# A change to a kernel

A Trainium2 kernel in Tile. Each change is traced through the code before it is run; then its result is given, and at the end why.

## The inputs

From the reference program:

~~~python
D_MODEL = 1024
BATCH = 1
SEQ = 512
DEPTH = 2
CTX_LEN = 256
GRID_W = 64
N_EVEN = (DEPTH + 1) // 2
N_ODD = DEPTH // 2
DEEPNORM_ALPHA = (2.0 * DEPTH) ** 0.25
DEEPNORM_BETA = (8.0 * DEPTH) ** -0.25
LN_EPS = 1e-5
RMS_EPS = 1e-6
N_MOD = 9
D_FF = 2816
MACARON_WEIGHT = 0.5
GDN_HEADS = 4
GDN_HEAD_DIM = 128
GDN_WIDTH = GDN_HEADS * GDN_HEAD_DIM
GDN_CONV = 5
GDN_CHUNK = 64
CONV_CH = D_MODEL // 2
CONV_WIDTH = 31
EVEN_SPLITS = (3 * GDN_WIDTH, 4 * GDN_WIDTH, 4 * GDN_WIDTH + 4 * GDN_HEADS)
EVEN_IN = 4 * GDN_WIDTH + 4 * GDN_HEADS + 2 * CONV_CH
EVEN_OUT = GDN_WIDTH + CONV_CH
ATT_HEADS = 8
ATT_KV_HEADS = 2
ATT_GROUP = ATT_HEADS // ATT_KV_HEADS
ATT_HEAD_DIM = 128
ATT_BLOCK = 128
ROPE_THETA = 10000.0
ODD_IN = (ATT_HEADS + 2 * ATT_KV_HEADS) * ATT_HEAD_DIM
ODD_OUT = ATT_HEADS * ATT_HEAD_DIM
kernel_name = "hybrid_gdn_conformer_gqa_dit_block"
~~~

The reference program's inputs, by name, type and shape:

~~~text
x: float32 [1, 512, 1024]
c: float32 [1, 1024]
ctx: float32 [1, 256, 1024]
c_ctx: float32 [1024]
ada_w: float32 [2, 1024, 9216]
ada_b: float32 [2, 9216]
ln_g: float32 [2, 3, 1024]
ln_b: float32 [2, 3, 1024]
ffn_w_gu: float32 [2, 2, 1024, 5632]
ffn_w_down: float32 [2, 2, 2816, 1024]
even_w_in: float32 [1, 1024, 3088]
even_qkv_conv: float32 [1, 5, 1536]
gdn_a_log: float32 [1, 2, 4]
gdn_dt_bias: float32 [1, 2, 4]
gdn_out_norm: float32 [1, 128]
cf_dw_conv: float32 [1, 31, 512]
cf_dw_bias: float32 [1, 512]
cf_ln_g: float32 [1, 512]
cf_ln_b: float32 [1, 512]
even_w_out: float32 [1, 1024, 1024]
attn_w_in: float32 [1, 1024, 1536]
attn_q_norm: float32 [1, 128]
attn_k_norm: float32 [1, 128]
attn_w_out: float32 [1, 1024, 1024]
~~~

## The kernel

This version passes the check below. Parts that the changes do not touch are left out, as marked.

~~~python
import contextlib
import heapq
import math
import numpy as np
import concourse.bass as bass
import concourse.bacc as bacc
import concourse.tile as tile
from concourse import mybir
F32 = mybir.dt.float32
F32R = mybir.dt.float32r
I32 = mybir.dt.int32
AF = mybir.ActivationFunctionType
ALU = mybir.AluOpType
PSUM = bass.MemoryType.PSUM
DRAM = bass.MemoryType.DRAM
class Tile:
    def __init__(self, name, shape, dt, pool, tag):
        self.name, self.shape, self.dt, self.pool, self.tag = name, list(shape), dt, pool, tag
        self.first = self.last = self.made = self.slot = None
        self.left = 0
        self.seen = []
class View:
    __slots__ = ("tile", "ap", "how")
    def __init__(self, tile, ap, how=()):
        self.tile, self.ap, self.how = tile, ap, how
    @property
    def shape(self):
        return self.ap.shape
    @property
    def dtype(self):
        return self.ap.dtype
    def __getitem__(self, i):
        return View(self.tile, self.ap[i], self.how + (("__getitem__", (i,), {}),))
    def _do(self, f, *a, **k):
        return View(self.tile, getattr(self.ap, f)(*a, **k), self.how + ((f, a, k),))
    def rearrange(self, *a, **k):
        return self._do("rearrange", *a, **k)
    def bitcast(self, *a):
        return self._do("bitcast", *a)
    def to_broadcast(self, *a):
        return self._do("to_broadcast", *a)
    def real(self):
        v = self.tile.made
        for f, a, k in self.how:
            v = getattr(v, f)(*a, **k)
        return v
# ... lines 47 to 72 left out
    def __init__(self, prog, name):
        self.prog, self.name = prog, name
    def __getattr__(self, f):
        return lambda *a, **k: self.prog.record(self.name, f, a, k)
SILU, EXP = 1, 2
SETS = {AF.Silu: SILU, AF.Exp: EXP, AF.Tanh: SILU | EXP}
def cols(v):
    return math.prod(v.shape[1:])
class Program:
    LAT = 0.2
    SAME = {"tensor": 0.0, "vector": 0.127, "scalar": 0.15, "gpsimd": 0.107, "sync": 0.2}
    WINDOW = 3.413
    def __init__(self, slots):
        self.dry = bacc.Bacc("TRN2", target_bir_lowering=False, num_devices=1)
        self.slots = slots
        self.ops, self.tiles, self.bias, self.labels = [], [], 0, []
        for e in ("tensor", "vector", "scalar", "gpsimd", "sync"):
            setattr(self, e, Engine(self, e))
    def tile(self, shape, dt, name, pool, tag=None):
        name = f"{name}_{len(self.tiles)}"
        t = Tile(name, shape, dt, pool, tag)
        self.tiles.append(t)
        return View(t, self.dry.dram_tensor(name, list(shape), dt).ap())
    @contextlib.contextmanager
    def rank(self, n):
        old, self.bias = self.bias, self.bias + n
        yield
        self.bias = old
# ... lines 101 to 164 left out
    def order(self, look=30.0, reserve=1, ahead=30.0):
        ops = self.ops
        N = len(ops)
# ... lines 168 to 207 left out
        def fits(o):
# ... lines 209 to 211 left out
            for t in o.tiles:
                if t.tag and t.slot is None:
                    if not free[t.tag] or free[t.tag][0][0] > now:
                        return False
                    if t.first != frontier and frontier < t.first:
                        m = occ[t.tag][frontier:t.first].max()
                        if m + (reserve if o.eng == "sync" and t.tag in ("p4",) else 0) >= self.slots[t.tag]:
                            return False
            return True
        while done < N:
            moved = False
            for e in engines:
                if idle[e] > now:
                    continue
                s, r = soon[e], ready[e]
                while s and s[0][0] <= now:
                    n = heapq.heappop(s)[1]
                    heapq.heappush(r, (ops[n].pri, n))
                pick, aside, other = None, [], None
                tries = 0
                while r and tries < 60:
                    c = heapq.heappop(r)
                    o = ops[c[1]]
                    tries += 1
                    if not fits(o):
                        aside.append(c)
                        continue
                    if e == "scalar" and o.set and table and not o.set & table:
                        if other is None:
                            other = c
                            continue
                        aside.append(c)
                        continue
                    pick = c
                    break
                if other is not None:
                    if pick is None or pick[0] > other[0] + 250:
                        if pick is not None:
                            aside.append(pick)
                        pick = other
                    else:
                        aside.append(other)
                for c in aside:
                    heapq.heappush(r, c)
                if pick is None:
                    continue
                o = ops[pick[1]]
                moved = True
                cost = o.cost
                if e == "scalar" and o.set:
                    if table and not o.set & table:
                        cost += 1.28
                        table = o.set
                    else:
                        table = o.set & table if table else o.set
                for t in o.tiles:
                    if t.tag and t.slot is None:
                        t.slot = heapq.heappop(free[t.tag])[1]
                        if frontier < t.first:
                            occ[t.tag][frontier:t.first] += 1
                if e == "tensor":
                    while now >= edge:
                        warm = busy > 0.75 * self.WINDOW or warm and busy > 0.33 * self.WINDOW
                        busy, edge = 0.0, edge + self.WINDOW
                    if not warm:
# ... lines 277 to 279 left out
                o.at = len(seq)
                seq.append(o)
                idle[e] = now + cost
                o.end = now + cost
# ... lines 284 to 287 left out
                for t in o.tiles:
                    t.left -= 1
                    end_of[t] = max(end_of.get(t, 0.0), o.end)
                    if t.left == 0 and t.tag:
                        heapq.heappush(free[t.tag], (end_of[t] + self.LAT, t.slot))
                        occ[t.tag][frontier:t.last + 1] -= 1
                for u in users[o.n]:
                    q = ops[u]
                    q.wait -= 1
                    q.est = max(q.est, o.end + (self.SAME[o.eng] if q.eng == o.eng else self.LAT + 0.08 * (q.eng == "tensor")))
                    if not q.wait:
                        heapq.heappush(soon[q.eng], (q.est, u))
                if e == "tensor":
                    for x in lines:
                        while x[2] < len(x[1]) and ops[x[1][x[2]]].start is not None:
                            x[2] += 1
                while frontier < N and ops[frontier].start is not None:
                    frontier += 1
            if not moved:
                nxt = [idle[e] for e in engines if idle[e] > now]
                nxt += [soon[e][0][0] for e in engines if soon[e] and soon[e][0][0] > now]
                nxt += [x[0] for v in free.values() for x in v if x[0] > now]
                if not nxt:
                    raise ValueError(f"stuck at {frontier} of {N}: {ops[frontier].lab} {ops[frontier].f}")
                now = min(nxt)
        self.time = max(o.end for o in ops)
        return seq
    def emit(self, tc, pools, seq):
        nc = tc.nc
        real = lambda v: v.real() if isinstance(v, View) else v
        self.names = {}
        with tc.manual_schedule():
            for o in seq:
                for t in o.tiles:
                    if t.made is None:
                        k = {"tag": f"{t.tag}{t.slot}", "bufs": 1} if t.tag else {}
                        t.made = pools[t.pool].tile(t.shape, t.dt, name=t.name, **k)
                f = getattr(getattr(nc, o.eng), o.f)
                i = f(*[real(x) for x in o.a], **{k: real(x) for k, x in o.k.items()})
                self.names[o.n] = i.ins.name
CTX, LAT = 256, 512
NT = CTX + LAT
FF = 2816
NF = FF // 128
ALPHA = 4.0 ** 0.25
MAGIC = 1597463007.0
BIG = 1e30
C_ = (0, CTX, 1)
L_ = (CTX, LAT, 0)
L1 = (CTX, 256, 0)
L2 = (CTX + 256, 256, 0)
class Feat:
    def __init__(self, net, K, dt=F32, ctx=True):
        page = lambda s: net.page(dt).rearrange("p (s n) -> p s n", s=s)
        self.C = [page(4) for _ in range(K // 4)] if ctx else None
        self.L = [page(2) for _ in range(K // 2)]
        self.K = K
    def groups(self, c0, n):
        if c0 < CTX:
            return [(4 * i, t[:, :, c0:c0 + n]) for i, t in enumerate(self.C)]
        return [(2 * i, t[:, :, c0 - CTX:c0 - CTX + n]) for i, t in enumerate(self.L)]
    def at(self, k, c0, n):
        t, s = (self.C, 4) if c0 < CTX else (self.L, 2)
        c0 -= 0 if c0 < CTX else CTX
        return t[k // s][:, k % s, c0:c0 + n]
    def pages(self):
        return (self.C or []) + self.L
class Net:
    SLOTS = {"b": 8, "p4": 46, "cA": 3, "cB": 3, "gate": 3, "nwt": 3, "lnS": 6, "gt": 5, "inv": 2, "ms": 8, "kv": 2, "qv": 4, "st": 4, "mx": 8}
    def __init__(self, io, out):
        self.nc, self.io, self.out = Program(self.SLOTS), io, out
    def bank(self):
        return self.nc.tile([128, 512], F32, "b", "psum", "b")
    def page(self, dt=F32):
        return self.nc.tile([128, 1024], dt, "p4", "work", "p4")
    def small(self, shape, tag):
        return self.nc.tile(shape, F32, tag, "work", tag)
    def const(self, shape, name, dt=F32):
        return self.nc.tile(shape, dt, name, "const")
    def dram(self, shape, name):
        return self.nc.tile(shape, F32, name, "dram")
    def mm3(self, ps, a, b, start, stop):
        mm = self.nc.tensor.matmul
        mm(ps, a[0], b[0], start=start, stop=False)
        mm(ps, a[0], b[1], start=False, stop=False)
        mm(ps, a[1], b[0], start=False, stop=stop)
    def halves(self, src, hi, lo):
        self.nc.scalar.activation(hi, src, AF.Copy)
        self.nc.vector.tensor_tensor(lo, src, hi.bitcast(F32), op=ALU.subtract)
    def weight(self, src, n=128):
        raw = self.page()
        self.nc.sync.dma_start(raw.rearrange("p (k n) -> p k n", n=n), src)
        hi, lo = self.page(F32R), self.page(F32R)
        self.halves(raw, hi, lo)
        return hi.rearrange("p (k n) -> p k n", n=n), lo.rearrange("p (k n) -> p k n", n=n)
    def rows_to_cols(self, dst, parts):
        nc = self.nc
        tot = sum(p.shape[0] for p in parts)
        raw = self.page()[0:tot, 0:128]
        o = 0
        for p in parts:
            nc.sync.dma_start(raw[o:o + p.shape[0], :], p)
            o += p.shape[0]
        ps = self.bank()
        nc.tensor.transpose(ps[:, 0:tot], raw, self.ident[0:tot, 0:tot])
        nc.vector.tensor_copy(dst, ps[:, 0:tot])
    def setup(self):
        nc = self.nc
        self.cond = self.const([128, 8, 32], "cond")
        craw = self.page()[0:16, 0:128]
        nc.sync.dma_start(craw[0:8, :], self.io["c"].rearrange("o (k p) -> (o k) p", p=128))
        nc.sync.dma_start(craw[8:16, :], self.io["c_ctx"].rearrange("(k p) -> k p", p=128))
        self.ident = self.const([128, 128], "ident")
        nc.gpsimd.memset(self.ident, 0.0)
        nc.gpsimd.affine_select(self.ident, self.ident, compare_op=ALU.not_equal, fill=1.0, base=0, pattern=[[-1, 128]], channel_multiplier=1)
        nc.gpsimd.memset(self.cond, 0.0)
        ps = self.bank()
        nc.tensor.transpose(ps[:, 0:16], craw, self.ident[0:16, 0:16])
        nc.scalar.activation(self.cond[:, :, 0:2], ps[:, 0:16].rearrange("p (m k) -> p k m", m=2), AF.Silu)
        self.ones32 = self.const([128, 32], "ones32")
        nc.vector.memset(self.ones32, 1.0)
        self.sel = {}
        for T in (2, 4):
            self.sel[T] = s = self.const([128, T, 128], f"sel{T}")
            nc.vector.memset(s, 0.0)
            for q in range(4):
                nc.vector.memset(s[32 * q:32 * q + 1, q % T, :], 1.0)
        self.mods = [self.const([128, 2, 72], f"mods{l}") for l in range(2)]
        self.xa = Feat(self, 8)
    def new_x(self):
        self.xh, self.xl = Feat(self, 8, F32R), Feat(self, 8, F32R)
    def x_pair(self, k, c0, n):
        return self.xh.at(k, c0, n), self.xl.at(k, c0, n)
    def params(self):
        io = self.io
        self.adab = self.const([128, 2, 72], "adab")
        for l in range(2):
            self.rows_to_cols(self.adab[:, l, :], [io["ada_b"][l].rearrange("(r p) -> r p", p=128)])
        self.lngb = self.const([128, 96], "lngb")
        self.rows_to_cols(self.lngb, [io["ln_g"].rearrange("a b (r p) -> (a b r) p", p=128),
                                      io["ln_b"].rearrange("a b (r p) -> (a b r) p", p=128)])
        self.lnag = self.const([128, 96], "lnag")
        self.nc.vector.tensor_scalar(self.lnag, self.lngb, ALPHA, None, op0=ALU.mult)
    def load_x(self, tiles):
        nc = self.nc
        for t in tiles:
            raw = self.page()
            src = self.io["ctx"][0, 128 * t:128 * t + 128, :] if t < 2 else self.io["x"][0, 128 * (t - 2):128 * (t - 1), :]
            nc.sync.dma_start(raw, src)
            for h in range(2):
                ps = self.bank()
                for k in range(4):
                    nc.tensor.transpose(ps[:, 128 * k:128 * k + 128], raw[:, 512 * h + 128 * k:512 * h + 128 * k + 128], self.ident)
                v = ps.rearrange("p (k n) -> p k n", n=128)
                for k, dst in self.xa.groups(128 * t, 128):
                    if k // 4 == h:
                        nc.scalar.activation(dst, v[:, k % 4:k % 4 + dst.shape[1], :], AF.Copy)
    def ada(self, l, blk):
        nc = self.nc
        c0 = 2048 * blk
        nt = min(4, (9216 - c0) // 512)
        ps = self.bank()
        w = self.io["ada_w"][l].rearrange("(k p) n -> k p n", p=128)
        for k in range(8):
            for e in range(0, nt, 2):
                raw = self.page()
                nc.sync.dma_start(raw, w[k, :, c0 + 512 * e:c0 + 512 * e + 1024])
                for c in (e, e + 1):
                    nc.tensor.matmul(ps[32 * c:32 * c + 32, :], self.cond[:, k, :], raw[:, 512 * (c - e):512 * (c - e) + 512],
                                     start=k == 0, stop=k == 7, skip_group_check=True)
            yield
        P = 32 * nt
        sb = self.page()
        nc.scalar.activation(sb[0:P, 0:512], ps[0:P, :], AF.Copy)
        pt = self.bank()
        for j in range(4):
            nc.tensor.transpose(pt[:, 128 * j:128 * j + P], sb[0:P, 128 * j:128 * j + 128], self.ident[0:P, 0:P])
        m, b = self.mods[l], self.adab[:, l, :]
        o = 16 * blk
        for j in range(4):
            nc.vector.tensor_tensor(
                m[:, :, o:o + 4 * nt].rearrange("p m (c j) -> p m c j", j=4)[:, :, :, j],
                pt[:, 128 * j:128 * j + P].rearrange("p (c r) -> p r c", r=32)[:, 0:2, :],
                b[:, o:o + 4 * nt].rearrange("p (c j) -> p c j", j=4)[:, None, :, j].to_broadcast([128, 2, nt]),
                op=ALU.add)
        yield
    def adas(self, *blks):
        for l, b in blks:
            yield from self.ada(l, b)
    def chunk(self, l, i):
        return self.mods[l][:, :, 8 * i:8 * i + 8]
    def coef(self, l, i, gb=None):
        nc = self.nc
        t, s = self.chunk(l, i), self.chunk(l, i + 1)
        A = self.small([128, 2, 8], "cA")
        nc.vector.tensor_scalar(A, s, 1.0, None, op0=ALU.add)
        if gb is None:
            return A, t
        B = self.small([128, 2, 8], "cB")
        g, b = gb
        nc.vector.tensor_tensor(B, A, b[:, None, :].to_broadcast([128, 2, 8]), op=ALU.mult)
        nc.vector.tensor_tensor(B, B, t, op=ALU.add)
        nc.vector.tensor_tensor(A, A, g[:, None, :].to_broadcast([128, 2, 8]), op=ALU.mult)
        return A, B
    def half_gate(self, l, i):
        g = self.small([128, 2, 8], "gate")
        self.nc.vector.tensor_scalar(g, self.chunk(l, i), 0.5, None, op0=ALU.mult)
        return g
    def ln_cols(self, l, i):
        o = (l * 3 + i) * 8
        return (self.lngb[:, o:o + 8], self.lngb[:, 48 + o:48 + o + 8],
                self.lnag[:, o:o + 8], self.lnag[:, 48 + o:48 + o + 8])
    def rsqrt(self, y, v):
        nc = self.nc
        p, n = v.shape[0], v.shape[1]
        u = self.small([128, 128], "nwt")[0:p, 0:n]
        nc.vector.tensor_scalar(y.bitcast(I32), v.bitcast(I32), -0.5, MAGIC, op0=ALU.mult, op1=ALU.add)
        nc.vector.tensor_scalar(v, v, -0.5, None, op0=ALU.mult)
        for _ in range(3):
            nc.vector.tensor_tensor(u, y, y, op=ALU.mult)
            nc.vector.tensor_tensor(u, u, v, op=ALU.mult)
            nc.vector.scalar_tensor_tensor(y, u, 1.5, y, op0=ALU.add, op1=ALU.mult)
    def spread(self, S, T):
        ps = self.bank()
        p = S.shape[0]
        for c in range(T):
            self.nc.tensor.matmul(ps[:, 128 * c:128 * c + 128], self.sel[T if p == 128 else 4][0:p, c, :], S, start=True, stop=True)
        return ps
    def normalize(self, groups, n, eps):
        nc = self.nc
        T = n // 128
        nk = sum(g.shape[1] for g in groups)
        inv = 1.0 / (128 * nk)
        def colsum(ps, src, k, R):
            for s in range(src.shape[1]):
                for c in range(T):
                    q = (k + s) % R * T + c
                    nc.tensor.matmul(ps[32 * q:32 * q + 32, 0:128], self.ones32, src[:, s, 128 * c:128 * c + 128],
                                     start=k + s < R, stop=k + s >= nk - R, skip_group_check=True)
            return k + src.shape[1]
        ps = self.bank()
        k = 0
        for g in groups:
            k = colsum(ps, g, k, 4 // T)
        S = self.small([128, 128], "lnS")
        nc.vector.tensor_scalar(S, ps[:, 0:128], inv, None, op0=ALU.mult)
        pm = self.spread(S, T)
        ps = self.bank()
        k = 0
        for g in groups:
            s = g.shape[1]
            nc.vector.tensor_tensor(g, g, pm[:, None, 0:n].to_broadcast([128, s, n]), op=ALU.subtract)
            sq = self.page()[:, 0:s * n].rearrange("p (s n) -> p s n", n=n)
            nc.scalar.activation(sq, g, AF.Square)
            k = colsum(ps, sq, k, 1)
        P = 32 * T
        V = self.small([128, 128], "lnS")
        R = self.small([128, 128], "lnS")
# ... lines 546 to 548 left out
        for g in groups:
            nc.vector.tensor_tensor(g, g, pr[:, None, 0:n].to_broadcast([128, g.shape[1], n]), op=ALU.mult)
    def normalize_x(self, c0, n):
        self.normalize([g for _, g in self.xa.groups(c0, n)], n, 1e-5)
    def modulate(self, c0, n, cond, A, B, ag, ab):
        nc = self.nc
        for (k, z), (_, h), (_, l) in zip(*(x.groups(c0, n) for x in (self.xa, self.xh, self.xl))):
            ns = z.shape[1]
            m = self.page()[:, 0:ns * n].rearrange("p (s n) -> p s n", n=n)
            for s in range(ns):
                a, b = A[:, cond, k + s:k + s + 1], B[:, cond, k + s:k + s + 1]
                (nc.gpsimd if s % 2 else nc.vector).tensor_scalar(m[:, s], z[:, s], a, b, op0=ALU.mult, op1=ALU.add)
                nc.scalar.activation(h[:, s], z[:, s], AF.Identity, scale=a, bias=b)
            nc.vector.tensor_tensor(l, m, h.bitcast(F32), op=ALU.subtract)
            if ag is None:
                nc.gpsimd.tensor_scalar(z, z, ALPHA, 0.0, op0=ALU.mult, op1=ALU.add)
            else:
                for s in range(ns):
                    nc.gpsimd.tensor_scalar(z[:, s], z[:, s], ag[:, k + s:k + s + 1], ab[:, k + s:k + s + 1], op0=ALU.mult, op1=ALU.add)
    def residual(self, ps, m, c0, n, gate, cond):
        x = self.xa.at(m, c0, n)
        self.nc.vector.scalar_tensor_tensor(x, ps[:, 0:n], gate[:, cond, m:m + 1], x, op0=ALU.mult, op1=ALU.add)
    def ffn(self, l, i, head, body, tail, gate, then, fill, first=None):
        nc = self.nc
        wgu = self.io["ffn_w_gu"][l, i].rearrange("(k p) n -> p k n", p=128)
        wd = self.io["ffn_w_down"][l, i].rearrange("(k p) n -> k p n", p=128)
        ctx = body[0][0] < CTX
        hid = {}
        def U(j):
            if j % 2 == 0:
                hid[j // 2] = Feat(self, 4, F32R, ctx)
            return [self.weight(wgu[:, :, o + 128 * j:o + 128 * j + 128]) for o in (0, FF)]
        def Dn(g):
            return [self.weight(wd[j][:, None, :], 1024) for j in (2 * g, 2 * g + 1)]
        def up(j, chs, w):
            h = hid[j // 2]
            for c0, n, cond in chs:
                pg, pu = self.bank(), self.bank()
                for (hi, lo), ps in zip(w, (pg, pu)):
                    for k in range(8):
                        self.mm3(ps[:, 0:n], (hi[:, k, :], lo[:, k, :]), self.x_pair(k, c0, n), k == 0, k == 7)
                sg = self.page()[:, 0:n]
                nc.scalar.activation(sg, pg[:, 0:n], AF.Silu)
                nc.vector.tensor_tensor(sg, sg, pu[:, 0:n], op=ALU.mult)
                self.halves(sg, h.at(2 * (j % 2), c0, n), h.at(2 * (j % 2) + 1, c0, n))
        def down(g, chs, w):
            h = hid[g]
            for c0, n, cond in chs:
                for m in range(8):
                    ps = self.bank()
                    for e in range(2):
                        self.mm3(ps[:, 0:n], tuple(x[:, 0, 128 * m:128 * m + 128] for x in w[e]),
                                 (h.at(2 * e, c0, n), h.at(2 * e + 1, c0, n)), e == 0, e == 1)
                    self.residual(ps, m, c0, n, gate, cond)
        G = NF // 2
        w0, w1 = U(0), U(1)
        for ch in head:
            up(0, [ch], w0)
            up(1, [ch], w1)
        if first:
            first()
        gate = self.half_gate(l, gate)
        for g in range(1, G):
            up(2 * g, body, U(2 * g))
            down(g - 1, body, Dn(g - 1))
            next(fill, None)
            next(fill, None)
            if g < G - 1:
                up(2 * g + 1, body, U(2 * g + 1))
                next(fill, None)
        for _ in fill:
            pass
        w = U(NF - 1)
        if then is None:
            d = self.last_weights(l, i, gate[:, 0, :])
            for ch in tail:
                up(NF - 1, [ch], w)
                for t in range((ch[0] - CTX) // 128, (ch[0] - CTX + ch[1]) // 128):
                    self.finish(d, hid[G - 1], t)
            return
        d = None
        for ch in tail:
            up(NF - 1, [ch], w)
            d = d or Dn(G - 1)
            for c in ([ch] if ch[1] == 256 else [(ch[0], 256, ch[2]), (ch[0] + 256, 256, ch[2])]):
                down(G - 1, [c], d)
                then(c)
R_CONV = 800
class Six:
    def __init__(self, net):
        self.pages = [net.page() for _ in range(3)]
    def __getitem__(self, t):
        return self.pages[t // 2][:, 512 * (t % 2):512 * (t % 2) + 512]
    def head(self, i, h):
        return self.pages[i].rearrange("p (t c) -> p t c", t=2)[:, :, 128 * h:128 * h + 128]
class Even:
    def even_params(self):
        nc, io = self.nc, self.io
        self.qw = self.const([128, 60], "qw")
        self.rows_to_cols(self.qw, [io["even_qkv_conv"][0].rearrange("j (i p) -> (j i) p", p=128)])
        self.dw = self.const([128, 124], "dw")
        self.rows_to_cols(self.dw, [io["cf_dw_conv"][0].rearrange("j (i p) -> (j i) p", p=128)])
        nc.vector.tensor_scalar(self.dw, self.dw, 0.5, None, op0=ALU.mult)
        self.cf = self.const([128, 13], "cf")
        self.rows_to_cols(self.cf, [io["cf_dw_bias"][0].rearrange("(i p) -> i p", p=128),
                                    io["cf_ln_g"][0].rearrange("(i p) -> i p", p=128),
                                    io["cf_ln_b"][0].rearrange("(i p) -> i p", p=128),
                                    io["gdn_out_norm"]])
        ab = self.const([128, 2, 8], "ab")
        nc.sync.dma_start(ab[:, 0, :], io["gdn_a_log"][0].rearrange("d h -> (d h)")[None, :].to_broadcast([128, 8]))
        nc.sync.dma_start(ab[:, 1, :], io["gdn_dt_bias"][0].rearrange("d h -> (d h)")[None, :].to_broadcast([128, 8]))
        nc.scalar.activation(ab[:, 0, :], ab[:, 0, :], AF.Exp)
        self.expa, self.dtb = ab[:, 0, :], ab[:, 1, :]
        self.cum = [self.const([128, 128], f"cum{d}") for d in range(2)]
        self.strict = [self.const([128, 128], f"strict{d}") for d in range(2)]
        self.incl = [self.const([128, 128], f"incl{d}") for d in range(2)]
        for d in range(2):
            s = 1 if d == 0 else -1
            for t, v, fill in ((self.cum[d], 1.0, 0.0), (self.incl[d], 0.0, -BIG)):
                nc.gpsimd.memset(t, v)
                nc.gpsimd.affine_select(t, t, pattern=[[s, 128]], compare_op=ALU.is_ge, fill=fill, base=0, channel_multiplier=-s)
            nc.gpsimd.memset(self.strict[d], 0.0)
            nc.gpsimd.affine_select(self.strict[d], self.strict[d], pattern=[[-s, 128]], compare_op=ALU.is_gt, fill=BIG, base=0, channel_multiplier=s)
        self.ones = self.const([128, 128], "ones")
        nc.vector.memset(self.ones, 1.0)
        self.same = self.const([128, 128], "same")
        nc.gpsimd.memset(self.same, 1.0)
        self.band(self.same.rearrange("p (b x) -> p b x", x=16), 16, 16, 0, 8)
        self.eye16 = self.const([128, 16, 16], "eye16")
        flat = self.eye16.rearrange("p r c -> p (r c)")
        nc.gpsimd.memset(flat, 0.0)
        nc.gpsimd.memset(flat[:, 0:256:17], 1.0)
        self.pair = {}
        for s in (16, 32):
            m = self.const([128, 128], f"pair{s}")
            nc.gpsimd.memset(m, 1.0)
            v = m.rearrange("p (b e x) -> p b e x", e=2, x=s)
            for e in range(2):
                self.band(v[:, :, e, :], 2 * s, s, s * (1 - e), 64 // s)
            self.pair[s] = m
    def band(self, v, pitch, size, off, nb):
        sel = self.nc.gpsimd.affine_select
        x = v.shape[2]
        sel(v, v, pattern=[[-pitch, nb], [0, x]], compare_op=ALU.is_ge, fill=0.0, base=-off, channel_multiplier=1)
        sel(v, v, pattern=[[pitch, nb], [0, x]], compare_op=ALU.is_ge, fill=0.0, base=off + size - 1, channel_multiplier=-1)
    def proj(self, c0):
        w = self.weight(self.io["even_w_in"][0].rearrange("(k p) n -> p k n", p=128)[:, :, c0:c0 + 128])
        bC, bL = self.bank(), self.bank()
        for ps, (o, n, _) in ((bC, C_), (bL, L_)):
            for k in range(8):
                self.mm3(ps[:, 0:n], (w[0][:, k, :], w[1][:, k, :]), self.x_pair(k, o, n), k == 0, k == 7)
        return bC, bL
    def gates(self):
        nc = self.nc
        bC, bL = self.proj(2048)
        sb = self.page()
        nc.scalar.activation(sb[0:16, 0:256], bC[0:16, 0:256], AF.Copy)
        nc.scalar.activation(sb[0:16, 256:768], bL[0:16, :], AF.Copy)
        pt = self.bank()
        for t in range(6):
            nc.tensor.transpose(pt[:, 16 * t:16 * t + 16], sb[0:16, 128 * t:128 * t + 128], self.ident[0:16, 0:16])
        pv = pt[:, 0:96].rearrange("p (t c) -> p t c", c=16)
        T = lambda name: self.const([128, 6, 8], name)
        self.beta = T("beta")
        g, x, u, s, r = (self.small([128, 6, 8], "gt") for _ in range(5))
        nc.vector.tensor_tensor(x, pv[:, :, 0:8], self.dtb[:, None, :].to_broadcast([128, 6, 8]), op=ALU.add)
        nc.vector.tensor_scalar(u, x, -1.0, None, op0=ALU.mult)
        nc.vector.tensor_tensor(u, u, x, op=ALU.min)
# ... lines 717 to 727 left out
        nc.vector.tensor_tensor(x, x, r, op=ALU.add)
        nc.vector.scalar_tensor_tensor(g, x, -1.0, self.expa[:, None, :].to_broadcast([128, 6, 8]), op0=ALU.mult, op1=ALU.mult)
        nc.scalar.activation(self.beta, pv[:, :, 8:16], AF.Exp, scale=-1.0)
        nc.vector.tensor_scalar(self.beta, self.beta, 1.0, None, op0=ALU.add)
# ... lines 732 to 735 left out
        for d in range(2):
            pd = pc[:, 64 + 24 * d:88 + 24 * d]
            nc.tensor.matmul(pd, self.cum[d], g[:, :, 4 * d:4 * d + 4], start=True, stop=True)
            nc.vector.tensor_copy(self.gc[:, :, 4 * d:4 * d + 4], pd.rearrange("p (t h) -> p t h", h=4))
        nc.tensor.matmul(pc[:, 0:48], self.ones, g.rearrange("p t c -> p (t c)"), start=True, stop=True)
        nc.vector.tensor_scalar(self.ngc, self.gc, -1.0, None, op0=ALU.mult)
        self.egl, self.etail, self.ebg = T("egl"), T("etail"), T("ebg")
# ... lines 743 to 757 left out
        x, acc = self.page(), self.page()
# ... lines 759 to 801 left out
    def conv31(self, i):
        nc = self.nc
        x, acc = self.gin[i], self.page()
        a = acc[:, 0:783]
        nc.vector.tensor_scalar(a, x[:, 0:783], self.dw[:, i:i + 1], None, op0=ALU.mult)
        for j in range(1, 31):
            nc.vector.scalar_tensor_tensor(a, x[:, j:j + 783], self.dw[:, 4 * j + i:4 * j + i + 1], a, op0=ALU.mult, op1=ALU.add)
        b = self.cf[:, i:i + 1]
        nc.scalar.activation(x[:, 0:256], acc[:, 0:256], AF.Identity, bias=b)
        nc.scalar.activation(x[:, 256:768], acc[:, 271:783], AF.Identity, bias=b)
    def conformer(self):
        nc = self.nc
        self.ch, self.cl = Feat(self, 4, F32R), Feat(self, 4, F32R)
        for c0, n, _ in (C_, L_):
            self.normalize([x[:, None, c0:c0 + n] for x in self.gin], n, 1e-5)
            for i in range(4):
                x = self.gin[i][:, c0:c0 + n]
                nc.scalar.activation(x, x, AF.Silu, scale=self.cf[:, 4 + i:5 + i], bias=self.cf[:, 8 + i:9 + i])
                self.halves(x, self.ch.at(i, c0, n), self.cl.at(i, c0, n))
    def zgate(self, h):
        nc = self.nc
        bC, bL = self.proj(1536 + 128 * h)
        v = self.page()[:, 0:NT]
        nc.scalar.activation(v[:, 0:CTX], bC[:, 0:CTX], AF.Silu)
        nc.scalar.activation(v[:, CTX:NT], bL, AF.Silu)
        nc.gpsimd.tensor_scalar(v, v, self.cf[:, 12:13], 0.0, op0=ALU.mult, op1=ALU.add)
        nc.sync.dma_start(self.z[h], v)
    def token_major(self, src, dst, scale=None):
        nc = self.nc
        for t in range(6):
            ps = self.bank()
            for h in range(4):
                nc.tensor.transpose(self.hs(ps, h), self.hs(src[t], h), self.ident)
            if scale is None:
                nc.scalar.activation(dst[t], ps, AF.Copy)
            else:
                nc.vector.tensor_tensor(self.by_head(dst[t]), self.by_head(ps), self.over(scale[:, t, :]), op=ALU.mult)
    def feature_major(self, src, dst):
        nc = self.nc
        for t in range(6):
            ps = self.bank()
            for h in range(4):
                nc.tensor.transpose(self.hs(ps, h), self.hs(src[t], h), self.ident)
            nc.scalar.activation(dst[t], ps, AF.Copy)
    def hs(self, ap, h):
        return ap[:, 128 * h:128 * h + 128]
    def by_head(self, ap):
        return ap.rearrange("p (h n) -> p h n", h=4)
    def over(self, v):
        return v[:, :, None].to_broadcast([128, 4, 128])
    def each(self, m):
        return m[:, None, :].to_broadcast([128, 4, 128])
    def row(self, t, d):
        p = self.page()
        r0 = 8 * t + 4 * d
        self.nc.sync.dma_start(p[:, 0:512], self.gcd[r0:r0 + 4, :].rearrange("r x -> (r x)")[None, :].to_broadcast([128, 512]))
        return p
    def make_m(self, t, d, M):
        nc = self.nc
        p = self.row(t, d)
        E = p[:, 512:1024]
        nc.gpsimd.tensor_tensor(self.by_head(E), self.by_head(p[:, 0:512]), self.each(self.strict[d]), op=ALU.add)
        k = self.kT[t]
        ps = self.bank()
# ... lines 866 to 872 left out
    def solve16(self, M, d, n, res):
        nc = self.nc
        m = 4 * n
        P = 8 * m
# ... lines 877 to 884 left out
        A = pg[0:P, 0:256].rearrange("p (r c) -> p r c", c=16)
# ... lines 886 to 888 left out
        X = pg[0:P, 256:512].rearrange("p (r c) -> p r c", c=16)
        U = pg[0:P, 512:768].rearrange("p (r c) -> p r c", c=16)
        T = pg[0:P, 768:1024].rearrange("p (r c) -> p r c", c=16)
# ... lines 892 to 911 left out
    def spread16(self, v, dst):
        self.nc.gpsimd.tensor_tensor(dst.rearrange("p (h b c) -> p h b c", h=4, c=16),
                                     v[:, :, None, :].to_broadcast([128, 4, 8, 16]),
                                     self.same.rearrange("p (b c) -> p b c", c=16)[:, None, :, :].to_broadcast([128, 4, 8, 16]), op=ALU.mult)
# ... lines 916 to 929 left out
    def level(self, G, s):
        nc = self.nc
        U, X, Y, C = G["U"], G["X"], G["Y"], G["C"][s]
        py = self.bank()
# ... lines 934 to 944 left out
    def last_level(self, G):
        nc = self.nc
        t, d = G["id"]
        M, U, X, Y = G["M"], G["U"], G["X"], G["Y"]
        lo, hi = slice(0, 64), slice(64, 128)
        a, b = (lo, hi) if d == 0 else (hi, lo)
        sub = lambda v, h, p, c: v[p, 128 * h + c.start:128 * h + c.stop]
        kb = self.page()[:, 0:512]
        nc.gpsimd.tensor_tensor(self.by_head(kb), self.by_head(self.kt[t]), self.over(self.ebg[:, t, 4 * d:4 * d + 4]), op=ALU.mult)
        py = self.bank()
# ... lines 955 to 969 left out
        raw, ET = p[:, 0:512], p[:, 512:1024]
        nc.gpsimd.tensor_tensor(self.by_head(ET), self.by_head(raw), self.each(self.incl[d]), op=ALU.add)
        G["at"], G["qe"], G["vb"], G["kt"] = (x[:, 512 * e:512 * e + 512] for x in (self.page(), self.page()) for e in range(2))
        k, q = self.kT[t], self.qT[t]
        ps = self.bank()
# ... lines 975 to 984 left out
    def step(self, G, first, last):
        nc = self.nc
        t, d = G["id"]
        S = self.S[d]
# ... lines 989 to 1018 left out
    def merge(self, t):
# ... lines 1020 to 1029 left out
        ps = self.bank()
# ... lines 1031 to 1035 left out
        nc.vector.tensor_tensor(m, ps, z, op=ALU.mult)
        for (k, h), (_, l) in zip(self.oh.groups(128 * t, 128), self.ol.groups(128 * t, 128)):
            self.halves(self.by_head(m)[:, k:k + h.shape[1]], h, l)
    def out_part(self, w, halves, ch, gate):
        c0, n, cond = ch
        for m in range(8):
            ps = self.bank()
            for k in range(4):
                self.mm3(ps[:, 0:n], tuple(x[:, 0, 128 * m:128 * m + 128] for x in w[k]),
                         tuple(x.at(k, c0, n) for x in halves), k == 0, k == 3)
            self.residual(ps, m, c0, n, gate, cond)
    def even(self, tail, then, fill):
# ... lines 1048 to 1063 left out
        def make(r, d):
            a, b = self.page(), self.page()
            M = [a[:, 0:512], a[:, 512:1024], b[:, 0:512]]
            ids = order[r][3 * d:3 * d + 3]
            for m, g in zip(M, ids):
                groups[g] = {"id": g, "M": m}
                self.make_m(*g, m)
            inv = self.solve16((a, M[2]), d, 3, b[:, 512:896])
            for n, g in enumerate(ids):
                groups[g]["inv"] = [x[:, n] for x in inv]
# ... lines 1074 to 1096 left out
        S = self.page()
# ... lines 1098 to 1100 left out
        for n, g in enumerate(seq):
            G = groups[g]
# ... lines 1103 to 1109 left out
        for _ in fill:
            pass
        gate = self.chunk(0, 5)
# ... lines 1113 to 1127 left out
    def pages_of(self, p):
        return p.rearrange("p s n -> p (s n)")
def rope_tables():
    n = 32
    inv = np.float32(10000.0) ** (-np.arange(n, dtype=np.float32) / np.float32(n))
    pos = np.arange(LAT)
    row, col = (pos // 64).astype(np.float32), (pos % 64).astype(np.float32)
    ang = np.concatenate([row[:, None] * inv, col[:, None] * inv], axis=-1).astype(np.float32)
    return np.stack([np.cos(ang), np.sin(ang)]).astype(np.float32)
R_OUT = 400
class Odd:
    def odd_params(self):
        nc, io = self.nc, self.io
# ... lines 1141 to 1169 left out
    def squares(self, ps, v):
        sq = self.page()
        for h in range(2):
            self.nc.scalar.activation(sq[:, 128 * h:128 * h + 128], ps[:, 128 * h:128 * h + 128], AF.Square, accum_out=v[:, h:h + 1])
    def rms(self, v, r):
        self.nc.vector.tensor_scalar(v, v, 1.0 / 128, 1e-6, op0=ALU.mult, op1=ALU.add)
        self.rsqrt(r, v)
    def tok_weights(self, cb):
        w = self.io["attn_w_in"][0].rearrange("(k p) n -> p k n", p=128)
        return [self.weight(w[:, k:k + 4, 256 * cb:256 * cb + 256], 256) for k in (0, 4)]
    def tok_proj(self, w, t):
        ps = self.bank()
        for k in range(8):
            hi, lo = w[k // 4]
            self.mm3(ps[:, 0:256], self.x_pair(k, 128 * t, 128), (hi[:, k % 4, :], lo[:, k % 4, :]), k == 0, k == 7)
        return ps
    def keys(self):
# ... lines 1187 to 1189 left out
        K = []
# ... lines 1191 to 1232 left out
    def head(self, g, h, q, dst):
# ... lines 1234 to 1236 left out
        P = []
        for t in range(4):
            lhs = tuple(x[:, 128 * t:128 * t + 128] for x in (qh, ql))
            pC, pL = self.bank(), self.bank()
            self.mm3(pC[:, 0:256], lhs, (kh[:, 0:256], kl[:, 0:256]), True, True)
            self.mm3(pL, lhs, (kh[:, 256:768], kl[:, 256:768]), True, True)
            m = self.small([128, 4], "mx")
            nc.vector.tensor_reduce(m[:, 0:1], pC[:, 0:256], axis=mybir.AxisListType.X, op=ALU.max)
            nc.vector.tensor_reduce(m[:, 1:2], pL, axis=mybir.AxisListType.X, op=ALU.max)
# ... lines 1246 to 1253 left out
            nc.gpsimd.tensor_scalar(p, p, m[:, 2:3], 0.0, op0=ALU.mult, op1=ALU.add)
            P.append(p)
        po = self.bank()
        for c in range(6):
            pt = self.bank()
            for t in range(4):
                nc.tensor.transpose(pt[:, 128 * t:128 * t + 128], P[t][:, 128 * c:128 * c + 128], self.ident)
            T = self.page(F32R)
            self.halves(pt, T[:, 0:512], T[:, 512:1024])
            self.mm3(po, (self.v[c][:, 128 * g:128 * g + 128], self.v[c][:, 256 + 128 * g:384 + 128 * g]),
                     (T[:, 0:512], T[:, 512:1024]), c == 0, c == 5)
        self.halves(po, dst[0].at(h, CTX, LAT), dst[1].at(h, CTX, LAT))
    def odd(self, tail, then, fill):
        nc = self.nc
        self.odd_params()
        self.kT = [[self.page(F32R)[:, 0:NT] for _ in range(2)] for _ in range(2)]
        v = [self.page(F32R) for _ in range(3)]
        self.v = [v[t // 2][:, 512 * (t % 2):512 * (t % 2) + 512] for t in range(6)]
        self.keys()
        gate = self.chunk(1, 5)
        wo = self.io["attn_w_out"][0].rearrange("(k p) n -> k p n", p=128)
        dst = [(Feat(self, 4, F32R, False), Feat(self, 4, F32R, False)) for _ in range(2)]
        out = lambda g: [self.weight(wo[k][:, None, :], 1024) for k in range(4 * g, 4 * g + 4)]
        Q = self.queries(0)
        for c in range(4):
            if c < 3:
                Q += self.queries(c + 1)
            for h in (2 * c, 2 * c + 1):
                self.head(h // 4, h % 4, Q[h], dst[h // 4])
            if c == 1:
                with nc.rank(R_OUT):
                    self.out_part(out(0), dst[0], L_, gate)
        for _ in fill:
            pass
        w = out(1)
        self.new_x()
        for ch in tail:
            self.out_part(w, dst[1], ch, gate)
            then(ch)
class Final:
    def rows(self, cols):
        nc = self.nc
        ps = self.bank()
        nc.tensor.transpose(ps[0:8, 0:128], cols, self.ident)
        sb = self.page()[0:8, 0:128]
        nc.vector.tensor_copy(sb, ps[0:8, 0:128])
        d = self.dram([8, 128], "row")
        nc.sync.dma_start(d, sb)
        r = self.page()
        nc.sync.dma_start(r, d.rearrange("r x -> (r x)")[None, :].to_broadcast([128, 1024]))
        return r
    def param_row(self, v):
        r = self.page()
        self.nc.sync.dma_start(r, v[None, :].to_broadcast([128, 1024]))
        return r
    def last_weights(self, l, i, gate):
        nc = self.nc
        g = self.rows(gate)
        self.lnrow = [self.param_row(self.io[n][l, 2]) for n in ("ln_g", "ln_b")]
        w = []
        for j in (NF - 2, NF - 1):
            raw = self.page()
            nc.sync.dma_start(raw, self.io["ffn_w_down"][l, i, 128 * j:128 * j + 128, :])
            nc.gpsimd.tensor_tensor(raw, raw, g, op=ALU.mult)
            p = self.page(F32R), self.page(F32R)
            self.halves(raw, *p)
            w.append(p)
        return w
    def finish(self, w, h, t):
        nc = self.nc
        c0 = CTX + 128 * t
        x = self.page()
        st = self.small([128, 8], "st")
        for e in range(2):
            ps = self.bank()
            for k in range(4):
                nc.tensor.matmul(ps[:, 128 * k:128 * k + 128], self.xa.at(4 * e + k, c0, 128), self.ident, start=k == 0, stop=False)
            for j in range(2):
                c = slice(512 * e, 512 * e + 512)
                self.mm3(ps, (h.at(2 * j, c0, 128), h.at(2 * j + 1, c0, 128)), (w[j][0][:, c], w[j][1][:, c]), False, j == 1)
            nc.scalar.activation(x[:, c], ps, AF.Copy, accum_out=st[:, e:e + 1])
        nc.vector.tensor_tensor(st[:, 2:3], st[:, 0:1], st[:, 1:2], op=ALU.add)
        nc.vector.tensor_scalar(st[:, 2:3], st[:, 2:3], -1.0 / 1024, None, op0=ALU.mult)
        sq = self.page()
        nc.scalar.activation(sq, x, AF.Square, bias=st[:, 2:3], accum_out=st[:, 3:4])
        nc.vector.tensor_scalar(st[:, 4:5], st[:, 3:4], 1.0 / 1024, 1e-5, op0=ALU.mult, op1=ALU.add)
        self.rsqrt(st[:, 5:6], st[:, 4:5])
        y = self.page()
        g, b = self.lnrow
        for e in range(2):
            c = slice(512 * e, 512 * e + 512)
            nc.vector.tensor_scalar(x[:, c], x[:, c], st[:, 2:3], st[:, 5:6], op0=ALU.add, op1=ALU.mult)
            nc.vector.tensor_tensor(y[:, c], x[:, c], g[:, c], op=ALU.mult)
            nc.vector.tensor_tensor(y[:, c], y[:, c], b[:, c], op=ALU.add)
            nc.sync.dma_start(self.out[0, 128 * t:128 * t + 128, c], y[:, c])
import numpy as np
from contextlib import ExitStack
R_START = 250
class Kernel(Even, Odd, Final, Net):
    def sub(self, l, i, mod):
        g, b, ag, ab = self.ln_cols(l, i)
        AB = []
        def then(ch):
            if not AB:
                AB.extend(self.coef(mod[0], mod[1], (g, b)))
            c0, n, cond = ch
            self.normalize_x(c0, n)
            self.modulate(c0, n, cond, AB[0], AB[1], ag, ab)
        return then
    def run(self):
        every = [C_, L_]
        split = [C_, L1, L2]
        drain = lambda *b: [None for _ in self.adas(*b)]
        self.setup()
        self.params()
        drain((0, 0))
        self.load_x((0, 1))
        A, B = self.coef(0, 0)
        self.new_x()
        self.modulate(0, CTX, 1, A, B, None, None)
        with self.nc.rank(R_START):
            self.load_x((2, 3, 4, 5))
            for c0, n, cond in (L1, L2):
                self.modulate(c0, n, cond, A, B, None, None)
        self.ffn(0, 0, split, every, every, 2, self.sub(0, 0, (0, 3)), self.adas((0, 2), (0, 3), (0, 4)),
                 lambda: drain((0, 1)))
        self.even_params()
        self.even(split, self.sub(0, 1, (0, 6)), iter(()))
        self.ffn(0, 1, split, every, every, 8, self.sub(0, 2, (1, 0)), self.adas((1, 0), (1, 1)))
        self.ffn(1, 0, split, every, every, 2, self.sub(1, 0, (1, 3)), self.adas((1, 2), (1, 3), (1, 4)))
        self.odd([L1, L2], self.sub(1, 1, (1, 6)), iter(()))
        self.ffn(1, 1, [L1, L2], [L_], [L1, L2], 8, None, iter(()))
    def emit(self, tc, ctx):
        pools = {"const": ctx.enter_context(tc.tile_pool(name="const", bufs=1)),
                 "work": ctx.enter_context(tc.tile_pool(name="work", bufs=1)),
                 "dram": ctx.enter_context(tc.tile_pool(name="scratch", bufs=1, space=DRAM)),
                 "psum": ctx.enter_context(tc.tile_pool(name="psum", bufs=1, space=PSUM))}
        self.nc.emit(tc, pools, self.nc.order())
_INS = ["x", "c", "ctx", "c_ctx", "ada_w", "ada_b", "ln_g", "ln_b", "ffn_w_gu", "ffn_w_down",
        "even_w_in", "even_qkv_conv", "gdn_a_log", "gdn_dt_bias", "gdn_out_norm",
        "cf_dw_conv", "cf_dw_bias", "cf_ln_g", "cf_ln_b", "even_w_out",
        "attn_w_in", "attn_q_norm", "attn_k_norm", "attn_w_out"]
def kernel(**inputs):
    import concourse.bacc as bacc
    from concourse.bass_utils import run_bass_kernel_spmd
    nc = bacc.Bacc("TRN2", target_bir_lowering=False, num_devices=1)
    arrays = {f"in_{n}_dram": np.ascontiguousarray(inputs[n]) for n in _INS}
    arrays["in_rope_dram"] = rope_tables()
    io = {k[3:-5]: nc.dram_tensor(k, a.shape, mybir.dt.from_np(a.dtype), kind="ExternalInput").ap() for k, a in arrays.items()}
    out = nc.dram_tensor("out_0_dram", (1, LAT, 1024), F32, kind="ExternalOutput").ap()
    with tile.TileContext(nc) as tc, ExitStack() as ctx:
        k = Kernel(io, out)
        k.run()
        k.emit(tc, ctx)
    r = run_bass_kernel_spmd(nc, [arrays], core_ids=[0])
    return r.results[0]["out_0_dram"]
~~~

## The check

Each version is built for the chip and then run in the instruction-level simulator with its race detector on. The run must end, and the outputs must be finite and agree with the reference within bounds. A version can fail by a data race, a semaphore race, a deadlock, NaN or inf, wrong values, a read of memory that it has not written, or a refusal by the build. The simulator fills memory that was never written with NaN and refuses most reads of bytes that still belong to an earlier tile. Tile gives a tile its slot at its first write; tiles of one tag take their slots in the order in which the code first writes them, while other ready work may be reordered; a deadlock over slots is found when the kernel is built.

## Change 1, to the kernel above

~~~diff
--- before.py
+++ after.py
@@ -336,6 +336,7 @@
 L_ = (CTX, LAT, 0)
 L1 = (CTX, 256, 0)
 L2 = (CTX + 256, 256, 0)
+R_ADA = 100
 class Feat:
     def __init__(self, net, K, dt=F32, ctx=True):
         page = lambda s: net.page(dt).rearrange("p (s n) -> p s n", s=s)
@@ -471,9 +472,41 @@
                 b[:, o:o + 4 * nt].rearrange("p (c j) -> p c j", j=4)[:, None, :, j].to_broadcast([128, 2, nt]),
                 op=ALU.add)
         yield
-    def adas(self, *blks):
-        for l, b in blks:
-            yield from self.ada(l, b)
+    def ada_sum(self, l, i, conds=2):
+        nc = self.nc
+        w = self.io["ada_w"][l].rearrange("(k p) n -> k p n", p=128)
+        acc = []
+        for k in range(8):
+            raw = self.page()
+            nc.sync.dma_start(raw, w[k, :, 1024 * i:1024 * i + 1024])
+            for m in range(conds):
+                c = self.cond[:, k, m:m + 1]
+                if k == 0:
+                    acc.append(self.page())
+                    nc.vector.tensor_scalar(acc[m], raw, c, None, op0=ALU.mult)
+                else:
+                    nc.vector.scalar_tensor_tensor(acc[m], raw, c, acc[m], op0=ALU.mult, op1=ALU.add)
+            yield
+        ps = self.bank()
+        for e in range(2):
+            for m in range(conds):
+                q = conds * e + m
+                nc.tensor.matmul(ps[32 * q:32 * q + 32, :], self.ones32, acc[m][:, 512 * e:512 * e + 512], start=True, stop=True, skip_group_check=True)
+        P = 64 * conds
+        sb = self.page()
+        nc.scalar.activation(sb[0:P, 0:512], ps[0:P, :], AF.Copy)
+        pt = self.bank()
+        for j in range(4):
+            nc.tensor.transpose(pt[:, 128 * j:128 * j + P], sb[0:P, 128 * j:128 * j + 128], self.ident[0:P, 0:P])
+        for e in range(2):
+            for m in range(conds):
+                q = conds * e + m
+                o = 8 * i + 4 * e
+                nc.vector.tensor_tensor(self.mods[l][:, m, o:o + 4], pt.rearrange("p (j x) -> p x j", x=128)[:, 32 * q, :], self.adab[:, l, o:o + 4], op=ALU.add)
+        yield
+    def ada_sums(self, l, *mods):
+        for i in mods:
+            yield from self.ada_sum(l, i, 1 if l == 1 and i > 4 else 2)
     def chunk(self, l, i):
         return self.mods[l][:, :, 8 * i:8 * i + 8]
     def coef(self, l, i, gb=None):
@@ -600,6 +633,10 @@
                         self.mm3(ps[:, 0:n], tuple(x[:, 0, 128 * m:128 * m + 128] for x in w[e]),
                                  (h.at(2 * e, c0, n), h.at(2 * e + 1, c0, n)), e == 0, e == 1)
                     self.residual(ps, m, c0, n, gate, cond)
+        def extra(n):
+            with nc.rank(R_ADA):
+                for _ in range(n):
+                    next(fill, None)
         G = NF // 2
         w0, w1 = U(0), U(1)
         for ch in head:
@@ -610,12 +647,12 @@
         gate = self.half_gate(l, gate)
         for g in range(1, G):
             up(2 * g, body, U(2 * g))
+            extra(2)
             down(g - 1, body, Dn(g - 1))
-            next(fill, None)
-            next(fill, None)
+            extra(2)
             if g < G - 1:
                 up(2 * g + 1, body, U(2 * g + 1))
-                next(fill, None)
+                extra(2)
         for _ in fill:
             pass
         w = U(NF - 1)
@@ -1363,10 +1400,10 @@
     def run(self):
         every = [C_, L_]
         split = [C_, L1, L2]
-        drain = lambda *b: [None for _ in self.adas(*b)]
+        drain = lambda *b: [None for _ in self.ada(*b)]
         self.setup()
         self.params()
-        drain((0, 0))
+        drain(0, 0)
         self.load_x((0, 1))
         A, B = self.coef(0, 0)
         self.new_x()
@@ -1375,12 +1412,12 @@
             self.load_x((2, 3, 4, 5))
             for c0, n, cond in (L1, L2):
                 self.modulate(c0, n, cond, A, B, None, None)
-        self.ffn(0, 0, split, every, every, 2, self.sub(0, 0, (0, 3)), self.adas((0, 2), (0, 3), (0, 4)),
-                 lambda: drain((0, 1)))
+        self.ffn(0, 0, split, every, every, 2, self.sub(0, 0, (0, 3)), self.ada_sums(0, 4, 5, 6, 7, 8),
+                 lambda: drain(0, 1))
         self.even_params()
         self.even(split, self.sub(0, 1, (0, 6)), iter(()))
-        self.ffn(0, 1, split, every, every, 8, self.sub(0, 2, (1, 0)), self.adas((1, 0), (1, 1)))
-        self.ffn(1, 0, split, every, every, 2, self.sub(1, 0, (1, 3)), self.adas((1, 2), (1, 3), (1, 4)))
+        self.ffn(0, 1, split, every, every, 8, self.sub(0, 2, (1, 0)), self.ada_sums(1, 0, 1, 2))
+        self.ffn(1, 0, split, every, every, 2, self.sub(1, 0, (1, 3)), self.ada_sums(1, 3, 4, 5, 6, 7, 8))
         self.odd([L1, L2], self.sub(1, 1, (1, 6)), iter(()))
         self.ffn(1, 1, [L1, L2], [L_], [L1, L2], 8, None, iter(()))
     def emit(self, tc, ctx):
~~~

### Trace

1. The hunks, in order.
 - `R_ADA = 100`: a new rank constant, no memory.
 - `adas` goes. `ada_sum(l, i, conds=2)` and `ada_sums` come in, touching tag `p4` (raw, `acc`, `sb`), tag `b` (`ps`, `pt`), and consts `cond`, `ones32`, `ident`, `adab`, `mods`.
 - `ffn` gains `extra(n)`, which advances `fill` under rank 100.
 - The two or one `next(fill, None)` calls become `extra(2)` in three places.
 - `drain` now wraps `self.ada`, called with `(0, 0)` and `(0, 1)`.
 - The three `ffn` calls take `ada_sums(0, 4..8)`, `ada_sums(1, 0, 1, 2)` and `ada_sums(1, 3..8)`.

2. Is every chunk of layer 0 still produced? `ada(0, 0)` has `c0 = 0`, `nt = 4` and writes mod columns 0 to 15, chunks 0 and 1. `ada(0, 1)` writes columns 16 to 31, chunks 2 and 3. The sums cover chunks 4 to 8, columns 32 to 71, with `conds = 2`. All 72 columns, both conditions, are covered. `half_gate(0, 2)` follows `first()`. `coef(0, 3)` reads chunks 3 and 4 in `then`, after `for _ in fill: pass`. Layer 0 has its writers in time.

3. Trip counts of `fill`. Each `ada_sum` yields 8 + 1 = 9 times. The first ffn has 5 sums, so 45 yields. With `G = 11`, g runs 1 to 10: six advances for g = 1 to 9, four for g = 10, total 58. The third ffn has 54 yields and the second 27. The drain loop would finish any remainder, so no body is left undone.

4. The accumulation. At k = 0, `acc.append(self.page())` and `tensor_scalar(acc[m], raw, c, None, op0=ALU.mult)` write all 1024 columns before k = 1 reads them. At k = 4, `acc[m] = raw * c + acc[m]` covers weight rows 512 to 639. At k = 7 the sum is complete per partition. `c` is `cond[:, k, m:m+1]`, a `[128, 1]` fp32 operand, which matches the pointer scalar form the Trainium skill gives for VectorE. The `cond` columns 0:2 come from the Silu in `setup`. Everything starts at partition 0, so the scalar_tensor_tensor inputs share a quadrant.

5. The partition sum in PSUM. For conds = 2, q = 2e + m is 0, 1, 2, 3, and `ps[32 * q:32 * q + 32, :]` is one quadrant, 512 fp32, one 2 KiB bank. Does one `start=True` destroy another's result? The Trainium skill's PSUM page says the first matmul clears bits only, over the bank and the quadrants written. Here each quadrant gets one matmul that is both start and stop, so no later add depends on a cleared bit. The outputs are fp32 from TensorE, and `ones32` is `[128, 32]`, giving 32 output partitions.

6. The return to columns. `sb[0:P, 0:512]` is filled with P = 128 for two conditions, 64 for one. Transpose j writes `pt[:, 128j : 128j + P]`. The final read is column 32q of each j block. For conds = 1, q is 0 or 1, so columns 0 and 32 are below 64: written. For conds = 2 the highest is 96, below 128. The value at partition p, block j is weight column 1024i + 512e + 128j + p, and its destination is column 8i + 4e + j. That agrees with `rows_to_cols`, where column r holds elements 128r + p. Shapes are `[128, 4]` on all three operands, and only one input is PSUM. Arithmetic is sound.

7. Slots. Could the new pages block the order? `xa` takes 2 + 4 = 6 pages, `xh` and `xl` 12, two live `hid` features 3 each, so 24. A pair of U or Dn weights adds 4 and a raw or two. Two `acc` pages, a raw and `sb` leave this well below 46. `fits` checks `occ` from the frontier to `t.first` before a later tile takes a slot, and rank 100 changes only priority. Parts of `order` are left out; the printed part shows no cycle caused by this change.

8. Layer 1. `ada_sums` calls `self.ada_sum(l, i, 1 if l == 1 and i > 4 else 2)`. Chunks 0 to 4 have both conditions. Chunks 5 to 8 run only m = 0, and the write is `self.mods[l][:, m, o:o + 4]`. So `mods[1][:, 0, 40:72]` is written and `mods[1][:, 1, 40:72]` is not. Who else writes it? `self.mods` is made by `self.const([128, 2, 72], ...)` in `setup` without a memset. `ada`, which writes `m[:, :, ...]` for both conditions, is now run only for layer 0. No printed line fills the remainder; `odd_params` is left out partly, and no printed line suggests that it touches `mods`.

9. Who reads those columns? Latents are condition 0 in `L_`, `L1`, `L2`, which suggests condition 1 is unnecessary. For chunk 5 that holds: `gate = self.chunk(1, 5)` is only a view, and `residual` reads `gate[:, cond, m:m + 1]` with cond = 0.

10. Chunks 6 and 7 are different. `odd([L1, L2], self.sub(1, 1, (1, 6)), ...)` makes `then(L1)` call `coef(1, 6, (g, b))`. There, `t, s = self.chunk(l, i), self.chunk(l, i + 1)`, and `chunk` returns `self.mods[l][:, :, 8 * i:8 * i + 8]`, both conditions. `nc.vector.tensor_scalar(A, s, 1.0, None, op0=ALU.add)` therefore reads `mods[1][:, 0:2, 56:64]`; the m = 1 half, 8 fp32 on each of 128 partitions, has never been written. `tensor_tensor(B, B, t, op=ALU.add)` then reads the unwritten half of columns 48 to 55.

11. Chunk 8: the last ffn runs `half_gate(1, 8)`, whose `tensor_scalar(g, self.chunk(l, i), 0.5, ...)` reads `mods[1][:, 0:2, 64:72]`, again half unwritten. `last_weights` later takes `gate[:, 0, :]` only.

12. Does the result stay clean? `modulate` uses `A[:, cond, ...]` with cond = 0 and the final gate uses row 0, so the NaN half would not reach the output arithmetically. The reads themselves still take place on every schedule, since the const tile has no other writer. The memory holds the simulator's NaN fill, and A's condition 1 half becomes NaN on the way.

13. Weighing. The generator arithmetic, PSUM use, slots and layer 0 coverage close. The fault met first is the read of the unwritten half of chunk 7 of layer 1 in `coef(1, 6)`, certain on every order; chunks 6 and 8 follow. NaN on the way is the same event seen one step later, and the primary description is a read of memory never written. The forecast is failure by G, with E as the nearest alternative name.

Verdict before the run: it reads memory that it has not written, or goes out of bounds (chance of passing: 6 in 100).

### Result

The version read memory that it had not written, or went out of bounds.

~~~text
RuntimeError: Attempt to read data for sbuf tensor mods1_8_11868 (id: 979) accessed memory that's partially uninitialized
~~~

## Trying a fix

Steps 8, 10 and 11 found this fault: `mods1` in the message is `self.mods[1]`, partially uninitialized in condition 1 of columns 40 to 71. A repair must supply finite values there. One memset beside the allocation covers both `coef(1, 6)` and `half_gate(1, 8)`, keeping `conds = 1`.

~~~diff
--- before.py
+++ after.py
@@ -415,4 +415,5 @@
                 nc.vector.memset(s[32 * q:32 * q + 1, q % T, :], 1.0)
         self.mods = [self.const([128, 2, 72], f"mods{l}") for l in range(2)]
+        nc.vector.memset(self.mods[1][:, 1, 40:72], 0.0)
         self.xa = Feat(self, 8)
     def new_x(self):
~~~

The memset fills exactly the 32 columns per partition that `ada_sum` skips, and it overlaps none of its writes. The unused half then becomes 1 in `A` before scaling and 0 in the gate, and latents still read condition 0. It takes no new slot. The added instruction can shift the order slightly, and a later fault could have been hidden, but the printed readers of chunks 5 to 8 are all covered. Chance of passing: 91 in 100.

The patched version passed the check.

The pass bears out that the missing bytes lay among those that the memset writes, and that no further fault lay behind them in the check; the patched version was not run on a chip. The sentence that a repair must supply finite values in columns 40 to 71 was too strong. Columns 40 to 47, chunk 5, needed none, since `residual` reads only `cond` 0 of that gate, and a repair at the readers needs no values at all. The patch ends the refused read by writing those bytes, for one more VectorE instruction. It changes no value that reaches the output, so it only makes the check quiet about a row that nobody uses. `coef` and `half_gate` still compute a condition 1 row that nobody uses. Narrowing their views would mend the same fault at the readers.

## Why change 1 failed

The deciding rule, that a VectorE read such as those in `coef` and `half_gate` must not touch unwritten bytes, comes from the check and the message. In the earlier kernel `ada` wrote `m[:, :, ...]` for both conditions, which protected the same readers. The message names no instruction, so `tensor_scalar(A, s, 1.0, ...)` as the first reader is likely rather than shown. By the code a chip would not be harmed: row 1 feeds only row 1 of `A`, `B` and the gate, and later readers take `cond` 0 or `gate[:, 0, :]`.

The trace in hindsight. The forecast was right. Step 8 decided it by counting which rows of `mods[1]` the one-condition call writes, and steps 10 and 11 found the whole-chunk readers. The ranking in step 13, with chunk 7 in `coef(1, 6)` first, stays likely only: the scheduler may reorder ready work and the message names the tensor alone. Step 12 went too far in letting `A` become NaN on the way: the simulator stopped the run at the read itself. Step 7 rested partly on left-out lines of `order`; the patched version keeps the same `ada_sum` pages and builds, so the slot doubt is settled for it. Its pass also supports steps 4 to 6 on the column sums in the simulator.

To carry over. When a change stops producing part of a tensor because later arithmetic ignores it, list every reader that takes the tensor whole, such as `chunk` in `coef` and `half_gate`, and check that each one is narrowed to the written part or that the rest is given a defined value.
